# A change to a kernel

A Trainium2 kernel in raw Bass. Each change is traced through the code before it is run; then its result is given, and at the end why.

## The inputs

From the reference program:

~~~python
D_MODEL = 1024
BATCH = 1
SEQ = 512
DEPTH = 1
D_MIX = 2 * D_MODEL
SSD_INNER = D_MIX // 2
SSD_HEAD_DIM = 64
SSD_HEADS = SSD_INNER // SSD_HEAD_DIM
SSD_GROUPS = 2
SSD_HEADS_PER_GROUP = SSD_HEADS // SSD_GROUPS
SSD_STATE = 128
CONV_WIDTH = 4
CONV_DIM = SSD_INNER + 2 * SSD_GROUPS * SSD_STATE
CHUNK = 128
POOL_WINDOWS = (2, 4, 8, 16)
POOL_WIDTH = D_MIX - SSD_INNER
POOL_GROUP_DIM = POOL_WIDTH // len(POOL_WINDOWS)
IN_PROJ_DIM = SSD_INNER + CONV_DIM + SSD_HEADS + POOL_WIDTH
MEM_LEN = 256
XATTN_HEADS = 4
XATTN_HEAD_DIM = D_MODEL // XATTN_HEADS
D_FF = int(math.ceil((8 * D_MODEL / 3) / 256) * 256)
EPS = 1e-6
DEPTH_2 = 2
CHUNK_2 = 64
Q_BLOCK = 128
N_MIXERS = 2
HEAD_DIM = 128
N_MEM = 256
MEM_HEADS = 4
MEM_WIDTH = MEM_HEADS * HEAD_DIM
MIX_WIDTH = 2 * D_MODEL
CONV_WIDTH_2 = MIX_WIDTH - MEM_WIDTH
CONV_KERNEL = 31
ATT_HEADS = (MIX_WIDTH - MEM_WIDTH) // HEAD_DIM
ATT_WIDTH = ATT_HEADS * HEAD_DIM
IDX_HEADS = 8
IDX_DIM = 64
TOPK_MAX = 256
NEG = -1e30
def setup_inputs(seed=0):
    out = dict(first_inputs(seed))
    for name, value in second_inputs(seed + 1).items():
        if name != "x":
            out[name + "_2"] = value
    return out
def setup_inputs(seed=0):
    import zlib
    import numpy as np
    out = dict(_drawn_inputs(seed))
    spreads = {}
    factors = {'conv_b': 2.897,
     'd_skip': 5.67,
     'ssd_norm': 4.102,
     'pool_scale': 4.26,
     'xattn_norm': 8.0,
     'mem_norm': 8.0,
     'ffn_norm': 3.824,
     'mem_2': 3.003,
     'mem_ln_g_2': 8.0,
     'mem_ln_b_2': 8.0,
     'a_conv_b_2': 8.0,
     'a_ln_g_2': 5.576,
     'a_ln_b_2': 8.0,
     'a_w_mkv_2': 3.614,
     'a_post_b_2': 4.059,
     'b_w_mkv_2': 4.921,
     'b_post_b_2': 5.681}
    for name, (base, spread) in spreads.items():
        noise = np.random.default_rng([zlib.crc32(name.encode()), seed]).standard_normal(out[name].shape)
        drawn = base * np.exp(spread * noise) if base else spread * noise
        out[name] = __import__('jax').numpy.asarray(drawn.astype(out[name].dtype))
    for name, factor in factors.items():
        out[name] = (out[name] * factor).astype(out[name].dtype)
    return out
~~~

## The kernel

This version passes the check below. Parts that the changes do not touch are left out, as marked.

~~~python
from contextlib import ExitStack
import numpy as np
import concourse.bass as bass
from concourse import mybir
ALU = mybir.AluOpType
ACT = mybir.ActivationFunctionType
AX = mybir.AxisListType
F32 = mybir.dt.float32
F32R = mybir.dt.float32r
P = 128
D = 1024
DT = D // P
T = 512
TT = T // P
MEM = 256
MT = MEM // P
KT = 8
WC = 256
EPS = 1e-6
LN_EPS = 1e-5
SSD_INNER = 1024
HEADS = 16
HD = 64
GROUPS = 2
HPG = HEADS // GROUPS
# ... lines 26 to 28 left out
XS = SSD_INNER // P
CHUNKS = T // P
WINDOWS = (2, 4, 8, 16)
PAD = 15
D_FF = 2816
XH_ = 4
Z0, XBC0, DT0, V0 = 0, 1024, 2560, 2576
# ... lines 36 to 49 left out
    at, n = {}, 0
    for name, size in sizes:
        at[name] = n
# ... lines 53 to 59 left out
JOBS, N_JOBS = plan(
    [("kv1_k", 4), ("kv1_v", 4), ("xbc", 6), ("dt", 1), ("v", 4), ("z", 4), ("pool", 1), ("wo_pool", 4),
     ("wo_ssd", 4), ("q1", 4), ("kva_k", 2), ("kva_v", 2), ("wo1", 4)]
    + [x for c, n in enumerate(FF_CHUNKS) for x in ((f"gu{c}", n), (f"down{c}", 4))]
    + [("kvb_k", 2), ("kvb_v", 2), ("a_glu", GLU_1), ("a_qm", 2), ("a_glu2", CT_ - GLU_1), ("a_gate", 8), ("a_out", 8),
       ("b_k", 1), ("b_v", 1), ("b_qi", 2), ("b_qm", 2), ("b_q", 6), ("b_gate", 8), ("b_out", 8)])
def mem_early_tasks(layer, n):
    return ([(f"mv{layer}_{n // 2 - 1}", 1)] if n >= 2 and n % 2 == 0 else []) + ([(f"mp{layer}_{n // 2}", 2)] if n % 2 else [])
def mem_late_tasks(layer, n):
    return [(f"ms{layer}_{n // 2}", 2)] if n < 8 and n % 2 == 0 else []
# ... lines 70 to 75 left out
def logit_banks(u):
    return 2 if UNITS[u][0] < 2 else 4
def slot_tasks(s):
    return [(f"bV{u}", 1) for u in units_of(s - 3)] + (mem_early_tasks(1, s + 1) if s < 8 else []) + \
# ... lines 80 to 89 stand in the diff
    + [t for n in range(9) for t in mem_early_tasks(0, n) + mem_late_tasks(0, n)] + [("a_mean", 1), ("a_var", 1), ("mean_a", 1), ("var_a", 1)]
    + [(f"idx{g}", 4) for g in range(5)] + mem_late_tasks(1, 0) + [t for n in range(N_SLOTS) for t in slot_tasks(n)]
    + [("mean_b", 1), ("var_b", 1), ("out", 8)])
def taps_after():
# ... lines 94 to 102 left out
BANK, BEFORE, CONV_BEFORE = [], [], []
# ... lines 104 to 131 left out
def program(nc, A, out):
    with ExitStack() as ctx:
        def sem(name):
            return ctx.enter_context(nc.semaphore(name))
# ... lines 136 to 138 left out
        def at(name, shape, offset, dt=F32):
            return nc.alloc_sbuf_tensor_at(name, shape, dt, offset=offset)
# ... lines 141 to 145 left out
        KB = 1024
# ... lines 147 to 150 left out
        rX = region(16 * KB)
        x_hi = at("x_hi", [P, DT, T], rX, F32R)
        x_lo = at("x_lo", [P, DT, T], region(16 * KB), F32R)
        rY = region(48 * KB)
        y_hi = at("y_hi", [P, 12, T], rY, F32R)
        y_lo = at("y_lo", [P, 12, T], rY + 24 * KB, F32R)
        rM = region(16 * KB)
# ... lines 158 to 168 left out
        tri = at("tri", [P, P], region(512))
# ... lines 170 to 178 left out
        mem1 = at("mem1", [P, MT, D], rS + 16 * KB)
# ... lines 180 to 184 left out
        xdt = at("xdt", [P, HEADS, HD], rS)
        xdd = at("xdd", [P, HEADS, HD], rS + 4 * KB)
        o = rS + 16 * ROW
        zs = at("zs", [P, TT, D], o)
        wbuf = at("wbuf", [P, 2, ROW], rM + 16 * KB - 8 * ROW)
        bT = at("bT", [P, GROUPS, T], o + 16 * KB)
        cT = at("cT", [P, GROUPS, T], o + 20 * KB)
        b_nat = at("b_nat", [P, CHUNKS, GROUPS * STATE], o + 24 * KB)
        cbm = at("cbm", [P, CHUNKS, GROUPS, P], o + 28 * KB)
        assert 16 * ROW + 32 * KB <= 41 * KB
# ... lines 195 to 200 stand in the diff
              enumerate(("dt_", "adt", "acs", "eacs", "dtd", "cdec"))]
        dt_, adt, acs, eacs, dtd, cdec = sm
# ... lines 203 to 208 stand in the diff
        pT = at("pT", [P, MT, XH_, T], rS + 16 * KB)
        pr = at("pr", [P, 2, XH_, MEM], rY + 16 * KB)
        mem2 = at("mem2", [P, MT, D], rY + 40 * KB)
        sst = at("sst", [P, TT, 4, XH_], rSm)
# ... lines 213 to 218 left out
        hc = at("hc", [P, CT_, HP + T], rY)
        ya_lo = at("ya_lo", [P, 8, T], rY + 26112, F32R)
        cacc = at("cacc", [P, T], rY + 26112 + 16 * KB)
        ya0_hi = at("ya0_hi", [P, 4, T], rS, F32R)
        sqa = [nring[:, 0, :], nring[:, 1, :]] + [at(f"sqa{i}", [P, T], rY + 26112 + 8 * KB + i * 2 * KB)[:] for i in range(4)]
# ... lines 224 to 282 left out
        w_used = sem("w_used")
        g_free = [sem("g_free0"), sem("g_free1")]
        t_ready = sem("t_ready")
        t_free = [sem(f"t_free{i}") for i in range(4)]
        const_ready = sem("const_ready")
        dve_chain, act_chain, pool_chain = sem("dve_chain"), sem("act_chain"), sem("pool_chain")
# ... lines 289 to 297 left out
        conv_ready, silu_ready = sem("conv_ready"), sem("silu_ready")
        xs_ready = sem("xs_ready")
        dtx, sp_e, sp_l, adt_ready = sem("dtx"), sem("sp_e"), sem("sp_l"), sem("adt_ready")
        ac_ready, ac_exp, small_ready = sem("ac_ready"), sem("ac_exp"), sem("small_ready")
        d_hi, d_lo, d_ready, pool_group = sem("d_hi"), sem("d_lo"), sem("d_ready"), sem("pool_group")
# ... lines 303 to 309 stand in the diff
        ys_hi, ys_lo = sem("ys_hi"), sem("ys_lo")
        h_done = sem("h_done")
        q_ready, mx_ready, e_ready, p_ready, pT_ready = sem("q_ready"), sem("mx_ready"), sem("e_ready"), sem("p_ready"), sem("pT_ready")
        o_hi, o_lo = sem("o_hi"), sem("o_lo")
        mem2_n, m2_hi, m2_lo, mvar = sem("mem2_n"), sem("m2_hi"), sem("m2_lo"), sem("mvar")
# ... lines 315 to 331 left out
        def w_cols(name, c0, k0=0):
            w = A[name][0]
            return lambda c: w[k0 * P:(k0 + KT) * P, bass.ds(c0 + c, WC)].rearrange("(k p) c -> p k c", p=P)
        block = ctx.enter_context(nc.Block())
        @block.sync
        def _(sp):
            def slot_free(j):
                sp.wait_ge(w_split, j - 1)
            def load(j, par, src, kt=KT, c=(0, WC)):
                h = kt // 2
                for a, b in ((0, h), (h, kt)):
                    sp.dma_start(w_raw[:, par, a:b, c[0]:c[1]], src[:, a:b, :]).then_inc(w_loaded[par], 16)
            def stream(base, n, src, step=WC):
                def one(j, par, c, wait=True):
                    if wait:
                        slot_free(j)
                    load(j, par, src(c))
                if base < 2 or n < 4:
                    for i in range(n):
                        one(base + i, (base + i) % 2, i * step, base + i >= 2)
                    return
                with sp.Fori(0, n // 2) as t:
                    for i in range(2):
                        one(t * 2 + (base + i), (base + i) % 2, t * (2 * step) + i * step)
                for i in range(n // 2 * 2, n):
                    one(base + i, (base + i) % 2, i * step)
            for s, rows in enumerate(PARAM_SETS):
                r = 0
                for name, arr, n in rows:
# ... lines 361 to 368 left out
                    sp.dma_start(p_rows[r:r + n, s, :], v).then_inc(in_small, 16)
                    r += n
            sp.dma_start(mem1[:], A["mem"][0].rearrange("(m p) d -> p m d", p=P)).then_inc(in_mem1, 16)
            sp.dma_start(x_nat[:], A["x"][0].rearrange("(m p) d -> p m d", p=P)).then_inc(in_x, 16)
            for i, n in enumerate(("dt_bias", "a_log", "d_skip")):
                sp.dma_start(bc[:, i, :], A[n][0].partition_broadcast(P)).then_inc(in_bc, 16)
            stream(JOBS["kv1_k"], 4, w_cols("w_kv", 0))
            stream(JOBS["kv1_v"], 4, w_cols("w_kv", D))
            stream(JOBS["xbc"], 6, w_cols("w_in", XBC0))
            j = JOBS["dt"]
# ... lines 379 to 389 stand in the diff
            stream(JOBS["wo_ssd"] + 2, 2, w_cols("w_out_mix", 2 * WC))
            stream(JOBS["q1"], 4, w_cols("w_q", 0))
            stream(JOBS["kva_k"], 2, w_cols("a_w_mkv_2", 0))
            stream(JOBS["kva_v"], 2, w_cols("a_w_mkv_2", MH_ * P))
            stream(JOBS["wo1"], 4, w_cols("w_o", 0))
            sp.wait_ge(kv_ready, 1)
            sp.wait_ge(t_ready, TASKS[f"s1_{TT - 1}"] + 2)
            sp.dma_start(k_m[0][:], k_t[:]).then_inc(kv_moved, 16)
            sp.dma_start(v_m[0][:], v_t[:]).then_inc(kv_moved, 16)
            f0 = 0
            for c, n in enumerate(FF_CHUNKS):
                gu = A["w_gate_up"][0].rearrange("(k p) c -> p k c", p=P)
                base = JOBS[f"gu{c}"]
                with sp.Fori(0, n // 2) as t:
                    for i in range(2):
                        par = (base + i) % 2
                        slot_free(t * 2 + (base + i))
                        for h in range(2):
                            src = gu[:, :, bass.ds(t * (2 * P) + (h * D_FF + (f0 + i) * P), P)]
                            sp.dma_start(w_raw[:, par, :, h * P:(h + 1) * P], src).then_inc(w_loaded[par], 16)
# ... lines 410 to 420 left out
            with sp.Fori(0, GLU_1 // 2) as t:
                for i in range(2):
                    par = (base + i) % 2
                    slot_free(t * 2 + (base + i))
                    for h in range(2):
                        sp.dma_start(w_raw[:, par, :, h * P:(h + 1) * P], aw[:, :, bass.ds(t * (2 * P) + (h * CW + i * P), P)]).then_inc(w_loaded[par], 16)
            stream(JOBS["a_qm"], 2, w_cols("a_w_in_2", 2 * CW))
            for i in range(GLU_1, CT_):
                j = JOBS["a_glu2"] + i - GLU_1
                slot_free(j)
                for h in range(2):
                    c = h * CW + i * P
                    sp.dma_start(w_raw[:, j % 2, :, h * P:(h + 1) * P], aw[:, :, c:c + P]).then_inc(w_loaded[j % 2], 16)
# ... lines 434 to 436 left out
            def out_halves(base, w):
                for i in range(4):
                    j = base + i
                    slot_free(j)
                    for h, r0 in enumerate((AH, 0)):
                        src = w[r0 * P:(r0 + 4) * P, i * WC:(i + 1) * WC].rearrange("(k p) c -> p k c", p=P)
                        sp.dma_start(w_raw[:, j % 2, 4 * h:4 * h + 4, :], src).then_inc(w_loaded[j % 2], 16)
# ... lines 444 to 449 left out
            for n, (c0, src, w) in enumerate(((0, int(o[1]), P), (P, int(o[4]), ID), (P + ID, int(o[4]), ID))):
                sp.dma_start(w_raw[:, j % 2, :, c0:c0 + w], bw[:, :, src:src + w]).then_inc(w_loaded[j % 2], 16)
            j = JOBS["b_v"]
            slot_free(j)
            for n, (c0, src, w) in enumerate(((0, int(o[2]), P), (P, int(o[5]), IH))):
                sp.dma_start(w_raw[:, j % 2, :, c0:c0 + w], bw[:, :, src:src + w]).then_inc(w_loaded[j % 2], 16)
# ... lines 456 to 462 left out
            for i in range(8):
                sp.wait_ge(on_ready, i + 1)
                m, h = i // 2, i % 2
                sp.dma_start(out[0, m * P:(m + 1) * P, h * T:(h + 1) * T], onat[:, i % 2, :]).then_inc(out_done[i % 2], 16)
            for done_sem in out_done:
                sp.wait_ge(done_sem, 16 * 4)
        @block.gpsimd
        def _(pool):
            pool_n = [0]
            def link(ins):
                pool_n[0] += 1
                ins.then_inc(pool_chain, 1)
                pool.wait_ge(pool_chain, pool_n[0])
# ... lines 476 to 491 left out
            def job(j, par, loads, used):
                pool.wait_ge(w_loaded[par], loads)
                if used is not None:
                    pool.wait_ge(w_used, used)
# ... lines 496 to 547 left out
        def _(pe):
# ... lines 549 to 562 left out
            def products_as_ready(j, hi, lo, wait, kt=KT, k0=0):
# ... lines 564 to 572 left out
                last.then_inc(w_used, 1)
# ... lines 574 to 581 left out
            def jobs(base, n, work):
                def one(j, par, free):
                    slot(j, par, free)
                    work(par).then_inc(w_used, 1)
# ... lines 586 to 595 left out
            def bank(i):
                if BEFORE[i]:
                    pe.wait_ge(t_free[BANK[i]], BEFORE[i])
                return t_bank[:, BANK[i], :]
            def statistic(i, n, src, base, used):
# ... lines 601 to 606 left out
                last.then_inc(t_ready, 1)
            def sq(k):
                return nring[:, k % 2, :]
            def squares_sum(i, nth, k0, k1):
                if k0 == 0:
                    bank(i)
                for k in range(k0, k1):
# ... lines 614 to 617 left out
                    else:
                        last.then_inc(t_ready, 1)
# ... lines 620 to 625 left out
            last.then_inc(t_ready, 1)
            b = bank(1)
            n = SET_ROWS[4]
            nc.tensor.transpose(b[:, 0:n], p_rows[0:n, 4, :], ident[0:n, 0:n]).then_inc(t_ready, 1)
            pe.wait_ge(mem1_n, MT)
            for i in range(4):
# ... lines 632 to 636 left out
                last.then_inc(t_ready, 1)
            pe.wait_ge(in_x, 16)
            for k in range(DT):
# ... lines 640 to 642 left out
                last.then_inc(t_ready, 1)
# ... lines 644 to 647 left out
            def xbc_T(i):
                pe.wait_ge(silu_ready, i + 1)
                b = bank(TASKS["xbcT"] + i)
                src = acc[:, i % 2, 0:T] if i < XS else bT[:, i - XS, :]
                for c in range(CHUNKS):
                    last = nc.tensor.transpose(b[:, c * P:(c + 1) * P], src[:, c * P:(c + 1) * P], ident[:])
                last.then_inc(t_ready, 1)
# ... lines 655 to 662 left out
            jobs(JOBS["dt"], 1, lambda par: products_nat(par, x_hi, x_lo, TT, n=HEADS))
            with_v = JOBS["v"]
            jobs(with_v, 2, lambda par: products_T(par, x_hi, x_lo))
            pe.wait_ge(adt_ready, 1)
# ... lines 667 to 681 stand in the diff
                b = bank(TASKS["cb"] + i)
                for q in range(4):
                    c, g = (4 * i + q) // GROUPS, q % GROUPS
# ... lines 685 to 691 stand in the diff
            for g in range(4):
                if g == 0:
                    pe.wait_ge(g_free[(j + 1) % 2], (j + 1) // 2)
                if g >= 2:
# ... lines 696 to 700 left out
            pe.nop().then_inc(w_used, 1)
            for c in range(CHUNKS):
                pe.wait_ge(xdt_ready, c + 1)
                if c < CHUNKS - 1:
                    for g in range(GROUPS):
                        b = bank(TASKS[f"state{c}"] + g)
                        nc.tensor.matmul(b, b_nat[:, c, g * STATE:(g + 1) * STATE], xdd[:, g * HPG:(g + 1) * HPG, :],
                                         start=True, stop=True).then_inc(t_ready, 1)
                if c:
                    pe.wait_ge(prev_ready, c)
                    for g in range(GROUPS):
                        b = bank(TASKS[f"yoff{c}"] + g)
                        nc.tensor.matmul(b, cT[:, g, c * P:(c + 1) * P], prev[:, g * HPG:(g + 1) * HPG, :],
                                         start=True, stop=True).then_inc(t_ready, 1)
                pe.wait_ge(m_ready, c + 1)
                for g in range(GROUPS):
# ... lines 717 to 726 stand in the diff
                for g in range(2):
                    b = bank(TASKS[f"yT{c}"] + g)
                    for q in range(4):
                        k = 4 * g + q
                        last = nc.tensor.transpose(b[:, q * P:(q + 1) * P], yv[:, k * P:(k + 1) * P], ident[:])
                    last.then_inc(t_ready, 1)
            products_as_ready(JOBS["wo_ssd"], x_hi, x_lo, lambda k: pe.wait_ge(ys_lo, 8 * (CHUNKS - 1) + k + 1))
            pe.wait_ge(mem2_n, MT)
            for i in range(4):
                b = bank(TASKS["mem2"] + i)
# ... lines 737 to 740 left out
                last.then_inc(t_ready, 1)
# ... lines 742 to 749 left out
            def p_T(m):
                pe.wait_ge(p_ready, m + 1)
                for mm in range(MT):
# ... lines 753 to 755 left out
                    last.then_inc(t_ready, 1)
            def scores(m):
                for q in range(2):
# ... lines 759 to 764 left out
                    last.then_inc(t_ready, 1)
# ... lines 766 to 777 left out
            for i in range(8):
# ... lines 779 to 781 left out
                last.then_inc(t_ready, 1)
# ... lines 783 to 806 left out
            def mem_early(layer, n):
                vn = v_m[layer]
                if n >= 2 and n % 2 == 0:
# ... lines 810 to 816 left out
                    last.then_inc(t_ready, 1)
                if n % 2:
                    m = n // 2
                    pe.wait_ge(mm_prob, 4 * layer + m + 1)
                    for mm in range(MT):
# ... lines 822 to 824 left out
                        last.then_inc(t_ready, 1)
            def mem_late(layer, n):
                kT = k_m[layer]
                if n < 8 and n % 2 == 0:
                    m = n // 2
                    pe.wait_ge(qm_ready, 2 * layer + 2)
                    for q in range(2):
# ... lines 832 to 836 left out
                        last.then_inc(t_ready, 1)
# ... lines 838 to 851 left out
            last.then_inc(t_ready, 1)
            jobs(JOBS["a_gate"] + 7, 1, lambda par: products_T(par, x_hi, x_lo))
            statistic(TASKS["a_var"], CT_, lambda k: sqa[k % len(sqa)], (csq_ready, 0), csq_used)
            def out_first(base, parts, lo0):
# ... lines 856 to 865 left out
                last.then_inc(w_used, 1)
# ... lines 867 to 876 left out
            def indexer(g):
                for i in range(4 * g, 4 * g + 4):
# ... lines 879 to 883 left out
                    nc.tensor.matmul(b[:, 0:W_OF[qb]], qiT[r, h // 2, qb * P:(qb + 1) * P], kiT[r, 0:W_OF[qb]],
                                     start=True, stop=True).then_inc(t_ready, 1)
            def transposed(u):
                pe.wait_ge(up_ready, u + 1)
                for kt in range(UNITS[u][0] + 1):
# ... lines 889 to 891 left out
                    last.then_inc(t_ready, 1)
# ... lines 893 to 939 left out
            for i in range(8):
# ... lines 941 to 945 left out
                last.then_inc(t_ready, 1)
        @block.scalar
        def _(act):
            def copy(o, i, scale=1.0):
                return nc.scalar.activation(o, i, ACT.Copy, scale=scale)
            def ready(i):
                act.wait_ge(t_ready, i + 1)
                return t_bank[:, BANK[i], :]
            def free(ins, i):
                ins.then_inc(t_free[BANK[i]], 1)
            act_n = [0]
            def link(ins):
                act_n[0] += 1
                ins.then_inc(act_chain, 1)
                act.wait_ge(act_chain, act_n[0])
# ... lines 961 to 966 left out
            def root(i, e=0):
# ... lines 968 to 970 left out
                act.nop().then_inc(t_free[BANK[i]], 1)
                act.nop().then_inc(std_ready, 1)
            def evac_pair(j, dst):
                act.wait_ge(w_used, j + 1)
# ... lines 975 to 980 left out
            nc.scalar.activation(mstat[:, 2:4], mstat[:, 0:2], ACT.Sqrt, bias=eps[:, 0:1], scale=1.0 / D).then_inc(mem1_sq, 1)
# ... lines 982 to 989 left out
            act.nop().then_inc(t_free[1], 1)
# ... lines 991 to 996 left out
            for k in range(DT):
# ... lines 998 to 1001 left out
                act.nop().then_inc(t_free[BANK[i]], 1)
# ... lines 1003 to 1007 left out
            for i in range(4):
# ... lines 1009 to 1011 left out
                act.wait_ge(w_used, j + 1)
                copy(k1[:, 2 * i:2 * i + 2, :], g_bank[:, 2 * (j % 2):2 * (j % 2) + 2, 0:MEM]).then_inc(g_free[j % 2], 1)
            for i in range(4):
                j = JOBS["kv1_v"] + i
                act.wait_ge(w_used, j + 1)
# ... lines 1017 to 1022 left out
            def raw_pair(i, base):
                j = base + i
                act.wait_ge(w_used, j + 1)
# ... lines 1026 to 1038 left out
            def silus(i):
                for f in range(2):
                    t = 2 * i + f
                    act.wait_ge(conv_ready, t + 1)
                    if t < XS:
                        dst = acc[:, f, 0:T]
                    elif t < XS + GROUPS:
                        dst = bT[:, t - XS, :]
                    else:
                        dst = cT[:, t - XS - GROUPS, :]
                    nc.scalar.activation(dst, acc[:, f, 0:T], ACT.Silu).then_inc(silu_ready, 1)
            def xbc_by_token(i):
                for f in range(2):
# ... lines 1052 to 1060 left out
                    act.nop().then_inc(t_free[BANK[r]], 1)
# ... lines 1062 to 1068 left out
            nc.scalar.activation(t2[:], t2[:], ACT.Exp).then_inc(sp_e, 1)
# ... lines 1070 to 1076 left out
                    copy(y_hi[:, k, :], acc[:, f, PAD:PAD + T]).then_inc(d_hi, 1)
            d_split(0)
            raw_pair(1, JOBS["v"])
            d_split(1)
            act.wait_ge(ac_ready, 1)
# ... lines 1082 to 1094 stand in the diff
                j = JOBS["z"] + i
                act.wait_ge(w_used, j + 1)
                for b in range(2):
                    ins = nc.scalar.activation(zs[:, 2 * b:2 * b + 2, i * WC:(i + 1) * WC],
# ... lines 1099 to 1101 left out
                act.nop().then_inc(zs_ready, 1)
            j = JOBS["pool"]
            for g in range(4):
                act.wait_ge(pool_group, g + 1)
# ... lines 1106 to 1116 stand in the diff
                    b = ready(TASKS[f"yT{c}"] + g)
                    for q in range(4):
                        k = 4 * g + q
                        copy(x_hi[:, k, c * P:(c + 1) * P], b[:, q * P:(q + 1) * P], col["ssd_norm"](k)).then_inc(ys_hi, 1)
            act.wait_ge(mvar, 1)
            nc.scalar.activation(mstat[:, 52:54], mstat[:, 52:54], ACT.Sqrt, bias=eps[:, 1:2]).then_inc(mvar_root, 1)
            for i in range(4):
                b = ready(TASKS["mem2"] + i)
# ... lines 1125 to 1132 left out
            def raw_hi_and_square(nth, h0, gain, hi):
                for i in range(4):
                    for k in (2 * i, 2 * i + 1):
                        act.wait_ge(h_done, h0 + k + 1)
# ... lines 1137 to 1141 left out
            def p_T(m):
                for mm in range(MT):
# ... lines 1144 to 1147 left out
                    act.nop().then_inc(t_free[BANK[i]], 1)
            def kv_evac(j, values, i, k_, v_):
                act.wait_ge(w_used, j + 1)
# ... lines 1151 to 1157 left out
            def exps1(m):
                act.wait_ge(mx_ready, m + 1)
                if m >= 2:
                    act.wait_ge(t_ready, TASKS[f"pT1_{m - 2}"] + 2)
                for q in range(2):
                    i = TASKS[f"s1_{m}"] + q
                    b = ready(i)
                    for s in range(2):
                        h = 2 * q + s
                        last = nc.scalar.activation(pr[:, m % 2, h, :], b[:, s * MEM:(s + 1) * MEM], ACT.Exp,
                                                    bias=sst[:, m, 1, h:h + 1], scale=1.0 / 16, accum_out=sst[:, m, 2, h:h + 1])
                    link(last)
                    act.nop().then_inc(t_free[BANK[i]], 1)
# ... lines 1171 to 1232 left out
            def glu_sigmoid(j, i):
                act.wait_ge(w_used, j + 1)
# ... lines 1235 to 1239 left out
            def qm_evac(layer, i, base):
                j = base + i
                act.wait_ge(w_used, j + 1)
# ... lines 1243 to 1245 left out
            def gate_evac(j, tile):
                act.wait_ge(w_used, j + 1)
# ... lines 1248 to 1250 left out
            def mem_early(layer, n):
                if n >= 2 and n % 2 == 0:
# ... lines 1253 to 1256 left out
                    act.nop().then_inc(t_free[BANK[i]], 1)
                    act.nop().then_inc(mm_o, 1)
                if n % 2:
                    m = n // 2
                    for mm in range(MT):
# ... lines 1262 to 1264 left out
                        act.nop().then_inc(t_free[BANK[i]], 1)
                        act.nop().then_inc(mm_pT, 1)
            def mem_late(layer, n):
                if n < 8 and n % 2 == 0:
                    m = n // 2
                    act.wait_ge(mm_max, 4 * layer + m + 1)
                    if m:
                        act.wait_ge(t_ready, TASKS[f"mp{layer}_{m - 1}"] + 2)
                    for q in range(2):
                        i = TASKS[f"ms{layer}_{m}"] + q
                        b = ready(i)
                        for s in range(2):
                            h = 2 * q + s
                            last = nc.scalar.activation(prm[:, h, :], b[:, s * MEM:(s + 1) * MEM], ACT.Exp,
                                                        bias=mst[:, 4 * layer + m, 1, h:h + 1], scale=float(P) ** -0.5,
                                                        accum_out=mst[:, 4 * layer + m, 2, h:h + 1])
                        link(last)
                        act.nop().then_inc(t_free[BANK[i]], 1)
# ... lines 1283 to 1333 left out
            for k in range(CT_):
                act.wait_ge(cn_ready, k + 1)
                nc.scalar.activation(hc[:, k, HP:HP + T], hc[:, k, HP:HP + T], ACT.Silu, bias=col["a_ln_b"](k),
                                     scale=col["a_ln_g"](k)).then_inc(cs_ready, 1)
# ... lines 1338 to 1442 left out
            act.wait_ge(w_used, JOBS["b_gate"] + 8)
# ... lines 1444 to 1446 left out
            for i in range(8):
# ... lines 1448 to 1452 left out
                act.nop().then_inc(t_free[BANK[r]], 1)
                act.nop().then_inc(on_ready, 1)
        @block.vector
        def _(dve):
            v = nc.vector
            chain = [0]
            def link(ins, behind=0):
                ins.then_inc(dve_chain, 1)
                chain[0] = chain[0] + 1
                dve.wait_ge(dve_chain, chain[0] - behind)
            def done(ins, *signals):
                link(ins)
                for s in signals:
                    dve.nop().then_inc(s, 1)
            def ready(i):
                dve.wait_ge(t_ready, i + 1)
                return t_bank[:, BANK[i], :]
# ... lines 1470 to 1481 left out
            def add_to_residual(base, n=4):
                for i in range(n):
                    j = base + i
                    dve.wait_ge(w_used, j + 1)
# ... lines 1486 to 1503 left out
            def rms_lo(base, k):
                dve.wait_ge(nhi_ready, base + k + 1)
                v.tensor_tensor(x_lo[:, k, :], nring[:, k % 2, :], x_hi[:, k, :].bitcast(F32), ALU.subtract).then_inc(nlo_ready, 1)
            dve.wait_ge(mem1_sq, 1)
            link(v.reciprocal(mstat[:, 4:6], mstat[:, 2:4]))
            for m in range(MT):
                v.tensor_scalar(mem1[:, m, :], mem1[:, m, :], mstat[:, 4 + m:5 + m], None, ALU.mult).then_inc(mem1_n, 1)
# ... lines 1511 to 1520 left out
            dve.wait_ge(t_ready, TASKS["x"] + DT)
# ... lines 1522 to 1526 left out
            for t in range(XT):
                f = t % 2
                dve.wait_ge(raw_ready, t + 1)
                if t >= 2:
                    dve.wait_ge(silu_ready, t - 1)
                    if t - 2 < XS:
                        dve.wait_ge(t_ready, TASKS["xbcT"] + t - 2 + 1)
# ... lines 1534 to 1540 left out
            dve.wait_ge(w_used, j + 1)
# ... lines 1542 to 1555 left out
            def window(i):
                w = WINDOWS[i]
                for f in range(2):
# ... lines 1559 to 1565 left out
                    src, s = raw, 1
                    bufs = {1: (acc,), 2: (wbuf, acc), 3: (acc, wbuf, acc), 4: (wbuf, acc, wbuf, acc)}[i + 1]
                    for b in bufs:
                        link(v.tensor_tensor(b[:, f, PAD:PAD + T], src[:, f, PAD:PAD + T], src[:, f, PAD - s:PAD - s + T], ALU.add))
                        src, s = b, 2 * s
# ... lines 1571 to 1573 left out
                    v.scalar_tensor_tensor(a[:, 16:T], a[:, 16:T], 1.0 / w, r[:, 16:T], ALU.mult, ALU.subtract).then_inc(d_ready, 1)
                for f in range(2):
                    k = 2 * i + f
                    dve.wait_ge(d_hi, k + 1)
                    v.tensor_tensor(y_lo[:, k, :], acc[:, f, PAD:PAD + T], y_hi[:, k, :].bitcast(F32), ALU.subtract).then_inc(d_lo, 1)
                dve.wait_ge(d_lo, 2 * i + 2)
            def bcast(t, c, n):
                return t[:, c, :].unsqueeze(2).to_broadcast([P, HEADS, n])
            window(0)
            r = TASKS["acs"]
            b = ready(r)
            fl = "p c h -> p (c h)"
            link(v.tensor_copy(acs[:].rearrange(fl), b[:, 0:64]))
            v.tensor_tensor(dtd[:].rearrange(fl), b[:, 64:128], acs[:].rearrange(fl), ALU.subtract)
            done(v.tensor_copy(cdec[:].rearrange(fl), b[:, 64:128]), t_free[BANK[r]], ac_ready)
            window(1)
            dve.wait_ge(ac_exp, 1)
            link(v.tensor_tensor(dtd[:], dtd[:], dt_[:], ALU.mult))
            window(2)
            window(3)
            for i in range(2):
                r = TASKS["cb"] + i
# ... lines 1596 to 1613 stand in the diff
                    dve.wait_ge(xs_ready, XS + GROUPS)
                ins = v.tensor_tensor(xdt[:], xv, bcast(dt_, c, HD), ALU.mult)
                if c < CHUNKS - 1:
                    ins = v.tensor_tensor(xdd[:], xv, bcast(dtd, c, HD), ALU.mult)
# ... lines 1618 to 1625 stand in the diff
            for k in range(8):
                dve.wait_ge(yp_hi, k + 1)
                ins = v.scalar_tensor_tensor(y_lo[:, k, :], g_bank[:, 2 * ((j + 1 + k // 2) % 2) + k % 2, :], col["pool_scale"](k),
                                             y_hi[:, k, :].bitcast(F32), ALU.mult, ALU.subtract)
                done(ins, yp_lo, *([g_free[j % 2]] * (k == 7)))
            for c in range(CHUNKS):
                xv = xs_nat(c).rearrange("p (h d) -> p h d", h=HEADS)
                halves = [slice(g * HPG, (g + 1) * HPG) for g in range(2)]
                if c:
                    dve.wait_ge(t_ready, TASKS[f"yT{c - 1}"] + 2)
                    for g in range(2):
                        r = TASKS[f"yoff{c}"] + g
                        b = ready(r).rearrange("p (h d) -> p h d", h=HPG)
                        v.tensor_tensor(y_nat[:, halves[g], :], b, eacs[:, c, halves[g]].unsqueeze(2).to_broadcast([P, HPG, HD]),
                                        ALU.mult).then_inc(t_free[BANK[r]], 1)
                    if c < CHUNKS - 1:
                        link(v.tensor_tensor(prev[:], prev[:], bcast(cdec, c, HD), ALU.mult))
                if c < CHUNKS - 1:
                    for g in range(2):
# ... lines 1645 to 1650 left out
                        if g == 0:
                            ins.then_inc(t_free[BANK[r]], 1)
                        else:
                            done(ins, t_free[BANK[r]], prev_ready)
                link(v.tensor_tensor(xdd[:], xv, bc[:, 2, :].unsqueeze(2).to_broadcast([P, HEADS, HD]), ALU.mult))
                for g in range(2):
                    r = TASKS[f"ydiag{c}"] + g
                    b = ready(r).rearrange("p (h d) -> p h d", h=HPG)
                    other = y_nat if c else xdd
                    ins = v.tensor_tensor(y_nat[:, halves[g], :], other[:, halves[g], :], b, ALU.add)
                    if g == 0:
                        ins.then_inc(t_free[BANK[r]], 1)
                    else:
                        done(ins, t_free[BANK[r]])
                if c:
# ... lines 1666 to 1673 stand in the diff
                    chunk_inputs(c + 1)
                j = JOBS["wo_pool"] + c
                dve.wait_ge(w_used, j + 1)
                for f in range(2):
# ... lines 1678 to 1681 left out
                    else:
                        done(ins, h_done, g_free[j % 2])
                for g in range(2):
                    r = TASKS[f"yT{c}"] + g
                    b = ready(r)
# ... lines 1687 to 1704 left out
            for m in range(MT):
                v.tensor_scalar(mem2[:, m, :], mem2[:, m, :], mstat[:, 40 + 2 * m:41 + 2 * m], mstat[:, 54 + m:55 + m],
                                ALU.subtract, ALU.mult).then_inc(mem2_n, 1)
            def m2_lo_part(k):
                dve.wait_ge(m2_hi, k + 1)
                v.tensor_tensor(m_lo[:, k, :], m2ring[:, k % 2, :], m_hi[:, k, :].bitcast(F32), ALU.subtract).then_inc(m2_lo, 1)
# ... lines 1711 to 1720 left out
            def residual_and_lo(base, nth, gain, hi, lo):
                for i in range(4):
                    j = base + i
                    dve.wait_ge(w_used, j + 1)
# ... lines 1725 to 1731 left out
                    for k in (2 * i, 2 * i + 1):
                        dve.wait_ge(nhi_ready, nth * DT + k + 1)
                        v.scalar_tensor_tensor(lo[:, k, :], hT[:, k, :], gain(k), hi[:, k, :].bitcast(F32),
                                               ALU.mult, ALU.subtract).then_inc(nlo_ready, 1)
# ... lines 1736 to 1738 left out
            for i in range(4):
                j = JOBS["q1"] + i
                dve.wait_ge(w_used, j + 1)
# ... lines 1742 to 1775 left out
            for c, n in enumerate(FF_CHUNKS):
                with loop(n // 2, 4) as t:
                    for i in range(2):
                        par = (JOBS[f"gu{c}"] + i) % 2
                        tile = t * 2 + (f0 + i + 1)
                        dve.wait_ge(w_used, t * 2 + (JOBS[f"gu{c}"] + i + 1))
# ... lines 1782 to 1787 left out
                        v.tensor_tensor(y_lo[:, d, :], ga[:, i:i + 1, :], y_hi[:, d, :].bitcast(F32), ALU.subtract).then_inc(ff_lo, 1)
                f0 += n
                add_to_residual(JOBS[f"down{c}"])
            def final_lo(k):
                dve.wait_ge(nhi_ready, 3 * DT + k + 1)
                v.tensor_tensor(x_lo[:, k, :], hT[:, k, :], x_hi[:, k, :].bitcast(F32), ALU.subtract).then_inc(nlo_ready, 1)
# ... lines 1794 to 1828 left out
            for b in range(2):
                dve.wait_ge(t_free[2 + b], CONV_BEFORE[b])
# ... lines 1831 to 2048 left out
~~~

## The check

Each version is built for the chip and then run in the instruction-level simulator with its race detector on. The run must end, and the outputs must be finite and agree with the reference within bounds. A version can fail by a data race, a semaphore race, a deadlock, NaN or inf, wrong values, a read of memory that it has not written, or a refusal by the build. The simulator fills memory that was never written with NaN and refuses most reads of bytes that still belong to an earlier tile. The race detector takes semaphore waits and drains, with what follows from them, as order. Queue order serves between TensorE's matmuls and transposes, except in the row-tile case below; on another engine it does not order a compute instruction's write after an earlier compute instruction's read, whatever the distance. It also counts as data races, when nothing orders them, two engines on one PSUM bank and 32-partition quadrant, reads included; two matmuls from different row tiles of one tiling mode into one bank and quadrant; and two Pool instructions in which different Q7 cores both read or both write the same 16 partitions, the cores being counted from each operand's start partition. A wait on an engine's compute instruction covers its earlier compute instructions. Most reads of SBUF or PSUM bytes last written under another tensor's name are refused, padding included.

## Change 1, to the kernel above

~~~diff
--- before.py
+++ after.py
@@ -80,10 +80,10 @@
         [(f"bT{u}", UNITS[u][0] + 1) for u in units_of(s - 2)] + ([("idx5", 4)] if s == 0 else []) + \
         [(f"bL{u}", logit_banks(u)) for u in units_of(s)] + (mem_late_tasks(1, s + 1) if s < 8 else [])
 TASKS, N_TASKS = plan(
-    [("params", 2), ("mem1", 4), ("x", DT), ("stat1", 1), ("xbcT", XS + GROUPS), ("acs", 1), ("cb", 2), ("abc0", 4)]
+    [("params", 2), ("mem1", 4), ("x", DT), ("stat1", 1), ("xbcT", XS + GROUPS), ("acs", 1), ("acsT", 1), ("cb", 2)]
     + [t for c in range(CHUNKS) for t in
        ([(f"state{c}", 2)] * (c < CHUNKS - 1) + [(f"yoff{c}", 2)] * (c > 0) + [(f"ydiag{c}", 2)]
-        + [(f"abc{c + 1}", 4)] * (c < CHUNKS - 1) + [(f"yT{c}", 2)])]
+        + [(f"yT{c}", 2)])]
     + [("mem2", 4), ("stat2", 1)]
     + [("s1_0", 2), ("s1_1", 2)] + [t for m in range(TT) for t in [(f"pT1_{m}", 2)] + ([(f"s1_{m + 2}", 2)] if m < TT - 2 else [])]
     + [("pv1", 8), ("stat3", 1), ("stat4", 1)]
@@ -195,6 +195,9 @@
         xs01 = at("xs01", [P, 2, D], rY + 16 * KB)
         xs23 = at("xs23", [P, 2, D], rY + 40 * KB)
         m_ = at("m_", [P, HEADS, P], rM)
+        m_xs = at("m_xs", [P, HEADS, P], rY + 16 * KB)
+        m_xl = at("m_xl", [P, DT, T], rX + 16 * KB)
+        acsT = at("acsT", [P, T], rM + 10 * KB)
         y_nat = at("y_nat", [P, HEADS, HD], rM + 8 * KB)
         prev = at("prev", [P, HEADS, HD], rM + 12 * KB)
         sm = [at(n, [P, CHUNKS, HEADS], rSm + 256 * i) for i, n in
@@ -203,6 +206,15 @@
         t1, t2, t3 = [at(n, [P, CHUNKS, HEADS], rM + 8 * KB + 256 * i) for i, n in enumerate(("t1", "t2", "t3"))]
         ysum = at("ysum", [P, 4, 2], rSm + 1536)
         inv_n = at("inv_n", [P, 4, 16], rSm + 1600)
+        acs_rows = nc.dram_tensor("acs_rows", (CHUNKS, HEADS, P), F32, kind="Internal").ap()
+        def decays(c, h0=0, h1=HEADS):
+            if c == 1:
+                return m_xl[:, h0 // 2:h1 // 2, 2 * P:4 * P].rearrange("p k (i q) -> p k i q", i=2)
+            return (m_xs if c == 3 else m_)[:, h0:h1, :].rearrange("p (k i) q -> p k i q", i=2)
+        def decay_of(c, h):
+            if c == 1:
+                return m_xl[:, h // 2, (2 + h % 2) * P:(3 + h % 2) * P]
+            return (m_xs if c == 3 else m_)[:, h, :]
         def xs_nat(c):
             return (xs01 if c < 2 else xs23)[:, c % 2, :]
         qT = at("qT", [P, DT, T], rS)
@@ -303,7 +315,8 @@
         mvar_root, m2_t = sem("mvar_root"), sem("m2_t")
         yp_hi, yp_lo = sem("yp_hi"), sem("yp_lo")
         zs_ready = sem("zs_ready")
-        diff_ready, seg_ready, m_ready = sem("diff_ready"), sem("seg_ready"), sem("m_ready")
+        acs_moved, acs_out, in_abc, relu_d = sem("acs_moved"), sem("acs_out"), sem("in_abc"), sem("relu_d")
+        seg_ready, m_ready = sem("seg_ready"), sem("m_ready")
         cb_ready = sem("cb_ready")
         xdt_ready, prev_ready, prev_used = sem("xdt_ready"), sem("prev_ready"), sem("prev_used")
         y_ready, ysq_ready, yr_ready, yn_ready = sem("y_ready"), sem("ysq_ready"), sem("yr_ready"), sem("yn_ready")
@@ -379,11 +392,30 @@
             slot_free(j)
             load(j, j % 2, A["w_in"][0][:, DT0:DT0 + HEADS].rearrange("(k p) c -> p k c", p=P), c=(0, HEADS))
             stream(JOBS["v"], 4, w_cols("w_in", V0))
-            stream(JOBS["z"], 4, w_cols("w_in", Z0))
+            def broadcast_decays(c):
+                src = acs_rows[c].rearrange("(k i) q -> k i q", i=2).partition_broadcast(P)
+                dst = decays(c)
+                for h in range(2):
+                    sp.dma_start(dst[:, 4 * h:4 * h + 4], src[:, 4 * h:4 * h + 4]).then_inc(in_abc, 16)
+            sp.wait_ge(acs_moved, 1)
+            sp.dma_start(acs_rows.rearrange("c h q -> h c q"), acsT[0:HEADS, :].rearrange("h (c q) -> h c q", c=CHUNKS)).then_inc(acs_out, 16)
+            stream(JOBS["z"], 2, w_cols("w_in", Z0))
+            sp.wait_ge(acs_out, 16)
+            broadcast_decays(0)
+            stream(JOBS["z"] + 2, 2, w_cols("w_in", Z0 + 2 * WC))
             j = JOBS["pool"]
             slot_free(j)
             load(j, j % 2, A["pool_w"][0].rearrange("g (k p) c -> p (g k) c", p=P))
-            stream(JOBS["wo_pool"], 4, w_cols("w_out_mix", 0, 8))
+            stream(JOBS["wo_pool"], 1, w_cols("w_out_mix", 0, 8))
+            sp.wait_ge(w_used, JOBS["z"] + 4)
+            broadcast_decays(1)
+            stream(JOBS["wo_pool"] + 1, 1, w_cols("w_out_mix", WC, 8))
+            sp.wait_ge(t_ready, TASKS["ydiag0"] + 2)
+            broadcast_decays(2)
+            stream(JOBS["wo_pool"] + 2, 1, w_cols("w_out_mix", 2 * WC, 8))
+            sp.wait_ge(y_ready, 2)
+            broadcast_decays(3)
+            stream(JOBS["wo_pool"] + 3, 1, w_cols("w_out_mix", 3 * WC, 8))
             stream(JOBS["wo_ssd"], 2, w_cols("w_out_mix", 0))
             sp.wait_ge(y_ready, CHUNKS)
             sp.dma_start(mem2[:], A["mem_2"][0].rearrange("(m p) d -> p m d", p=P)).then_inc(in_mem2, 16)
@@ -667,15 +699,11 @@
             b = bank(TASKS["acs"])
             nc.tensor.matmul(b[:, 0:64], tri[:], adt[:].rearrange("p c h -> p (c h)"), start=True, stop=True)
             nc.tensor.matmul(b[:, 64:128], ones[:], adt[:].rearrange("p c h -> p (c h)"), start=True, stop=True).then_inc(t_ready, 1)
+            b = bank(TASKS["acsT"])
+            for c in range(CHUNKS):
+                last = nc.tensor.matmul(b[0:HEADS, c * P:(c + 1) * P], adt[:, c, :], tri[:], start=True, stop=True)
+            last.then_inc(t_ready, 1)
             jobs(with_v + 2, 2, lambda par: products_T(par, x_hi, x_lo))
-            def a_bc(c):
-                for q in range(4):
-                    b = bank(TASKS[f"abc{c}"] + q)
-                    for i in range(4):
-                        h = 4 * q + i
-                        last = nc.tensor.matmul(b[:, i * P:(i + 1) * P], adt[:, c, h:h + 1].to_broadcast([P, P]), tri[:],
-                                                start=True, stop=True)
-                    last.then_inc(t_ready, 1)
             jobs(JOBS["z"], 2, lambda par: products_nat(par, x_hi, x_lo, TT))
             pe.wait_ge(silu_ready, XT)
             for i in range(2):
@@ -685,7 +713,6 @@
                     last = nc.tensor.matmul(b[:, q * P:(q + 1) * P], bT[:, g, c * P:(c + 1) * P], cT[:, g, c * P:(c + 1) * P],
                                             start=True, stop=True)
                 last.then_inc(t_ready, 1)
-            a_bc(0)
             jobs(JOBS["z"] + 2, 2, lambda par: products_nat(par, x_hi, x_lo, TT))
             j = JOBS["pool"]
             slot(j, j % 2, j // 2)
@@ -717,10 +744,8 @@
                     b = bank(TASKS[f"ydiag{c}"] + g)
                     for i in range(HPG):
                         h = g * HPG + i
-                        last = nc.tensor.matmul(b[:, i * HD:(i + 1) * HD], m_[:, h, :], xdt[:, h, :], start=True, stop=True)
+                        last = nc.tensor.matmul(b[:, i * HD:(i + 1) * HD], decay_of(c, h), xdt[:, h, :], start=True, stop=True)
                     last.then_inc(t_ready, 1)
-                if c < CHUNKS - 1:
-                    a_bc(c + 1)
                 jobs(JOBS["wo_pool"] + c, 1, lambda par: products_T(par, y_hi, y_lo))
                 pe.wait_ge(yn_ready, c + 1)
                 yv = y_nat[:].rearrange("p h d -> p (h d)")
@@ -1082,13 +1107,23 @@
             nc.scalar.activation(eacs[:], acs[:], ACT.Exp)
             nc.scalar.activation(dtd[:], dtd[:], ACT.Exp)
             nc.scalar.activation(cdec[:], cdec[:], ACT.Exp).then_inc(ac_exp, 1)
+            r = TASKS["acsT"]
+            b = ready(r)
+            link(copy(acsT[0:HEADS, :], b[0:HEADS, :]))
+            act.nop().then_inc(t_free[BANK[r]], 1)
+            act.nop().then_inc(acs_moved, 1)
             raw_pair(2, JOBS["v"])
             d_split(2)
             raw_pair(3, JOBS["v"])
             d_split(3)
             def decay(c):
-                act.wait_ge(diff_ready, c + 1)
-                nc.scalar.activation(m_[:], m_[:], ACT.Exp).then_inc(seg_ready, 1)
+                act.wait_ge(in_abc, 32 * (c + 1))
+                for h in range(HEADS):
+                    d = decay_of(c, h)
+                    ins = nc.scalar.activation(d, d, ACT.Relu, bias=acs[:, c, h:h + 1], scale=-1.0)
+                    ins.then_inc(relu_d, 1)
+                act.wait_ge(relu_d, HEADS * (c + 1))
+                nc.scalar.activation(decays(c), decays(c), ACT.Exp, scale=-1.0).then_inc(seg_ready, 1)
             for i in range(4):
                 if i == 2:
                     decay(0)
@@ -1106,11 +1141,11 @@
                 for f in range(2):
                     copy(y_hi[:, 2 * g + f, :], g_bank[:, 2 * ((j + 1 + g) % 2) + f, :], col["pool_scale"](2 * g + f)).then_inc(yp_hi, 1)
             for c in range(CHUNKS):
+                if c < CHUNKS - 1:
+                    decay(c + 1)
                 act.wait_ge(y_ready, c + 1)
                 link(nc.scalar.activation(xdd[:], y_nat[:], ACT.Square, accum_out=ysum[:, c, 0:1]))
                 nc.scalar.activation(ysum[:, c, 1:2], ysum[:, c, 0:1], ACT.Sqrt, bias=eps[:, 0:1], scale=1.0 / SSD_INNER).then_inc(ysq_ready, 1)
-                if c < CHUNKS - 1:
-                    decay(c + 1)
                 act.wait_ge(yr_ready, c + 1)
                 copy(y_nat[:], y_nat[:], ysum[:, c, 0:1]).then_inc(yn_ready, 1)
                 for g in range(2):
@@ -1596,18 +1631,6 @@
                 b = ready(r).rearrange("p (c q) -> p c q", c=4)
                 v.tensor_tensor(cbm[:, 2 * i:2 * i + 2].rearrange("p c g q -> p (c g) q"), b,
                                 tri[:].unsqueeze(1).to_broadcast([P, 4, P]), ALU.mult).then_inc(t_free[BANK[r]], 1)
-            def diff(c):
-                for q in range(4):
-                    r = TASKS[f"abc{c}"] + q
-                    b = ready(r)
-                    for i in range(4):
-                        h = 4 * q + i
-                        ins = v.tensor_scalar(m_[:, h, :], b[:, i * P:(i + 1) * P], acs[:, c, h:h + 1], 0.0, ALU.subtract, ALU.min)
-                    if q < 3:
-                        ins.then_inc(t_free[BANK[r]], 1)
-                    else:
-                        done(ins, t_free[BANK[r]], diff_ready)
-            diff(0)
             def chunk_inputs(c):
                 xv = xs_nat(c).rearrange("p (h d) -> p h d", h=HEADS)
                 if c == 0:
@@ -1618,8 +1641,8 @@
                 ins.then_inc(xdt_ready, 1)
                 dve.wait_ge(seg_ready, c + 1)
                 for g in range(GROUPS):
-                    ms = m_[:, g * HPG:(g + 1) * HPG, :]
-                    ins = v.tensor_tensor(ms, ms, cbm[:, c, g, :].unsqueeze(1).to_broadcast([P, HPG, P]), ALU.mult)
+                    ms = decays(c, g * HPG, (g + 1) * HPG)
+                    ins = v.tensor_tensor(ms, ms, cbm[:, c, g, :].unsqueeze(1).unsqueeze(1).to_broadcast([P, HPG // 2, 2, P]), ALU.mult)
                 ins.then_inc(m_ready, 1)
             chunk_inputs(0)
             j = JOBS["pool"]
@@ -1666,8 +1689,6 @@
                     link(v.tensor_tensor(y_nat[:], y_nat[:], xdd[:], ALU.add))
                 dve.wait_ge(zs_ready, 4)
                 v.tensor_tensor(y_nat[:], y_nat[:], zs[:, c, :].rearrange("p (h d) -> p h d", h=HEADS), ALU.mult).then_inc(y_ready, 1)
-                if c < CHUNKS - 1:
-                    diff(c + 1)
                 dve.wait_ge(ysq_ready, c + 1)
                 v.reciprocal(ysum[:, c, 0:1], ysum[:, c, 1:2]).then_inc(yr_ready, 1)
                 if c < CHUNKS - 1:
~~~

### Trace

1. Hunks, in order.
- Task plan: `acsT` (1) added, every `abc{c}` (4) removed. `BANK`, `BEFORE` and `CONV_BEFORE` follow the plan.
- Tensors: `m_xs` at rY+16K (8 KiB), `m_xl` at rX+16K (16 KiB, over x_lo), `acsT` at rM+10K (2 KiB).
- DRAM `acs_rows`, plus helpers `decays` and `decay_of`.
- Semaphores: `acs_moved`, `acs_out`, `in_abc`, `relu_d` added; `diff_ready` removed.
- SP: one DMA acsT to DRAM, four broadcasts back, interleaved with the z and wo_pool streams.
- PE: four acsT matmuls added, `a_bc` removed, ydiag weights from `decay_of`.
- ACT: acsT evacuation, 16 Relu and one Exp per chunk, `decay(c+1)` moved before the y_ready wait.
- DVE: `diff` removed, mask multiply uses a 4-D view.

2. Algebra. acsT row h, column q is the sum over k of adt[k,c,h]·tri[k,q], the running sum at q. Relu with `scale=-1.0` and bias acs gives max(acs_k - acs_q, 0). Exp with `scale=-1.0` gives exp(min(acs_q - acs_k, 0)), the same as the removed subtract/min followed by Exp. The row layout "h c q" read back as `acs_rows[c]` by (k i) matches h = 2k+i. Values agree.

3. Operands. The acsT matmuls write partitions 0..15 and 4·128 = 512 fp32 columns, one bank. Each has `start=True` on disjoint columns, so clearing bits never loses a sum. Its reader is ACT, which may read PSUM. Relu bias is a [P,1] SBUF pointer. Closed.

4. Task pairing. `acsT` is produced once, evacuated once, with one `t_free`. Every `abc` producer, reader and free is removed with its task. `diff_ready` has no printed waiter left. Closed.

5. m_xl. Chunk 1 uses columns 256..511 of x_lo's bytes. The overwrite waits `sp.wait_ge(w_used, JOBS["z"] + 4)`, after the last z product that reads x_lo. Chunk 0 and 1 normalised parts go to columns 0..255, disjoint. Chunk 2 reaches columns 256..383 only after ydiag1. Closed by that column split.

6. m_xs. rY+16K..24K is xs01. The write waits `sp.wait_ge(y_ready, 2)`, and DVE's final xs01 read for c=1 (the `bc[:, 2, :]` product) precedes that increment. Later chunks read xs23 at rY+40K. The wo_pool inputs are y_hi k<8 (up to rY+16K) and y_lo from rY+24K. Closed. m_ for chunk 2 waits ydiag0, the last reader of chunk 0's m_; closed.

7. acsT neighbours in rM, in bytes: acsT = [10240, 12288). t1..t3 start at 8192 and end at 8960, clear of it. y_nat = [8192, 12288), used only in the chunk loop. wbuf starts at 16384 - 8·ROW. The slice `PAD:PAD + T` requires ROW ≥ 15+512 = 527, and `assert 16 * ROW + 32 * KB <= 41 * KB` gives ROW ≤ 576. So wbuf starts at no more than 16384 - 4216 = 12168. Its f=0 payload starts 60 bytes later, at no more than 12228, and spans 2048 bytes. At least [12228, 12288), columns 497..511 of acsT in partitions 0..15, is shared. A larger ROW makes the overlap larger.

8. Is wbuf still live when acsT is? `bufs` gives wbuf to windows 1, 2 and 3. ACT's order is `d_split(0)`, `raw_pair(1)`, `d_split(1)`, `act.wait_ge(ac_ready, 1)`, three Exps, acsT copy, `raw_pair(2)`. The copy in `d_split(1)` takes acc, the result of window(1) whose end increments `d_ready`; the wait line itself is left out. With that wait, window(1)'s wbuf accesses precede the acsT copy, so this pair is probably ordered.

9. Window(2) against the copy. Window(2) consumes raw from `raw_pair(2)`, issued on ACT after `link(copy(acsT...))`, which waits for its own completion. ACT's write therefore precedes window(2). This pair closes too.

10. Window(2) against the DMA. SP does `sp.wait_ge(acs_moved, 1)`, then `sp.dma_start(acs_rows..., acsT[0:HEADS, :]...).then_inc(acs_out, 16)`. DVE goes from `dve.wait_ge(ac_exp, 1)` to window(2): acc, then wbuf, then acc. The wbuf write covers bytes from 12228 or lower in all partitions while the DMA reads them in partitions 0..15. Could anything carry `acs_out` to DVE? Its only waiter is SP, after two z loads. The v+2 and v+3 weights that feed `raw_pair(2)` and `raw_pair(3)` were queued before the acsT DMA. The Trainium skill's DMA page says only a DMA's full completion count shows it done, and neither queue nor engine orders DMAs. Unchanged left-out lines cannot name the new semaphore. Nothing orders this DMA read with the DVE write: a data race in window(2), and again in window(3).

11. Pads. In window(2) the third add reads wbuf with s=4 from element PAD-4, byte 12212 or lower for f=0. Those bytes were last written as acsT in partitions 0..15. Unless left-out lines 1559 to 1565 clear the pad again, this read is refused. It comes after the wbuf write of step 10 in the same window.

12. `in_abc` counting. ACT waits 32 for chunk 0. SP issues broadcast 1 once z's four products are done. z+2 and z+3 need the evacuations of z+0 and z+1, both before `decay(0)`, and their weights, which SP queues after broadcast 0. But broadcast 2, issued after ydiag0, may be issued while broadcast 1 is unconfirmed, and its increments can help fill ACT's wait for 64. The skill's DMA page warns about exactly this with a shared semaphore. It is a semaphore race as well, at ACT's wait for 64, but later than window(2).

13. DRAM round trip: broadcasts follow `sp.wait_ge(acs_out, 16)`, so acs_rows has landed. Moving `decay(c+1)` before the y_ready wait: broadcast 1 needs z, broadcast 2 needs ydiag0, broadcast 3 needs y_ready 2. For c=2, ACT waits for broadcast 3, while y_ready 2 comes from chunk 1, already done. No cycle shows.

14. Weighing. The acsT/wbuf overlap follows from printed sizes for every permitted ROW, and no wait orders the DMA read with window(2)'s write. It is met before the possible stale pad read, and before the `in_abc` semaphore race. The forecast is a data race on SBUF between SP's DMA out of acsT and the Vector write of wbuf.

Verdict before the run: it fails with a data race (chance of passing: 5 in 100).

### Result

The version failed with a data race.

~~~text
RaceCondition: Single-core race (core 0)
WRITE(wbuf_85) without proper synchronization with prior op READ(acsT_95) that updates acs_out to 16, but this WRITE only waited on acs_out >= 0. The prior op is SDMA packets on HWDGE queue of SP (qSPDynamicHW) engines 0,1,2,3,4,5,6,7,8,9,10,11,12,13,14,15 (#64 on engine 0).
Prior Instruction I-317 :  SP DMACopy wait:S[acs_moved]>=1 out=[dt.float32@acs_rows_set:[[128, 16], [2048, 4], [1, 128]]] in=[dt.float32@acsT_95_set:[[512, 16], [128, 4], [1, 128]]] queue=qSPDynamicHW mode=Copy oob_is_err=True cce_op=AluOpType.bypass single_packet=False ant_dge_precooked=True  update:S[acs_out]+=16
Current Instruction I-11468 : DVE TensorTensor wait:S[dve_chain]>=71 out=[dt.float32@wbuf_85_set+15:[[1056, 128], [1, 512]]] in=[dt.float32@acc_81_set+15:[[1056, 128], [1, 512]], dt.float32@acc_81_set+13:[[1056, 128], [1, 512]]] op=AluOpType.add  update:S[dve_chain]++1
~~~

## Trying a fix

Step 10: at `ROW` 528 `wbuf` starts at rM+12160, inside `acsT`'s end at 12288; I-11468 writes while I-317 reads. `acsT` must end below `wbuf`. Also mended: step 12's `in_abc`, and `cbm`, whose same-engine wait left with `diff(0)`.

~~~diff
--- before.py
+++ after.py
@@ -198,5 +198,5 @@
         m_xs = at("m_xs", [P, HEADS, P], rY + 16 * KB)
         m_xl = at("m_xl", [P, DT, T], rX + 16 * KB)
-        acsT = at("acsT", [P, T], rM + 10 * KB)
+        acsT = at("acsT", [P, T], rM + 14 * KB - 8 * ROW)
         y_nat = at("y_nat", [P, HEADS, HD], rM + 8 * KB)
         prev = at("prev", [P, HEADS, HD], rM + 12 * KB)
@@ -394,4 +394,6 @@
             stream(JOBS["v"], 4, w_cols("w_in", V0))
             def broadcast_decays(c):
+                if c:
+                    sp.wait_ge(in_abc, 32 * c)
                 src = acs_rows[c].rearrange("(k i) q -> k i q", i=2).partition_broadcast(P)
                 dst = decays(c)
@@ -1630,6 +1632,6 @@
                 r = TASKS["cb"] + i
                 b = ready(r).rearrange("p (c q) -> p c q", c=4)
-                v.tensor_tensor(cbm[:, 2 * i:2 * i + 2].rearrange("p c g q -> p (c g) q"), b,
-                                tri[:].unsqueeze(1).to_broadcast([P, 4, P]), ALU.mult).then_inc(t_free[BANK[r]], 1)
+                done(v.tensor_tensor(cbm[:, 2 * i:2 * i + 2].rearrange("p c g q -> p (c g) q"), b,
+                                     tri[:].unsqueeze(1).to_broadcast([P, 4, P]), ALU.mult), t_free[BANK[r]])
             def chunk_inputs(c):
                 xv = xs_nat(c).rearrange("p (h d) -> p h d", h=HEADS)
~~~

`acsT` becomes [10112, 12160) in rM: above `t3`'s end at 8960 and ending where `wbuf` begins. `y_nat` is written after the `acs_out`, `in_abc` and `seg_ready` chain. Each later broadcast now follows the counted increments, and DMA completion needs no consumer, so no cycle arises. `done` orders `cbm` before its reads. The remaining risk is a left-out tensor in rM or x_lo's bytes, or an ordering lost with `diff`; passing is more likely than not. Chance of passing: 66 in 100.

The patched version passed the check.

The run confirms that the message's race is gone and that no other fault shows; the patched version was not run on a chip. The shift of `acsT` cures the overlap. The `in_abc` waits and the `cbm` link were not tested alone, so neither is proven necessary. Each later broadcast now waits until the earlier ones complete, which gives up their overlap. One semaphore per chunk would keep it.

## Why change 1 failed

The rule is the Trainium skill's, on its DMA page: only the full completion count shows that a DMA is done. Before the change no printed DMA read these bytes of rM. In the printed lines of that phase only the window code on DVE touches `wbuf`, and its own `link` waits kept those accesses in order.

A chip could be harmed too, because a late read would send window sums to DRAM as chunk 3's running sums. How often that would happen is not run.

The trace in hindsight. The forecast was right, by the cause the message names. Steps 7 and 10 decided it, and both hold: the ROW bounds forced an overlap, and `acs_out` never reached DVE. The bound of 12228 recounts to 12220 at the real ROW of 528.

Steps 8 and 11 leaned on left-out lines. The result settles that `window(2)` meets the overlap first. The stale pad read of step 11 and the shared `in_abc` count of step 12 were not run by themselves. The patched version has neither: the bytes are no longer shared, and each later broadcast is ordered after the increments that ACT's earlier wait counts.

Step 4 closed the removal of `diff` without noting that its `done(...)` also gave DVE a wait between the `cbm` write and its later read on the same engine. That likely second race was not run by itself, and the patched version puts the wait back.

To carry over. When a change places a new buffer by hand inside a shared region and a DMA reads it, add up its bytes against every tensor still live there. Then check that the next writer of any shared byte waits, directly or through others, on that DMA's completion.
